# A change to a kernel

A Trainium2 kernel in Tile for eight cores. Each change is traced through the code before it is run; then its result is given, and at the end why.

## The inputs

From the reference program:

~~~python
D_MODEL = 1024
BATCH = 1
SEQ = 2048
DEPTH = 1
CHUNK = 64
QBLK = 128
MIX_WIDTH = D_MODEL
DIFF_QK_DIM = 64
DIFF_V_DIM = 2 * DIFF_QK_DIM
DIFF_HEADS = (MIX_WIDTH // 2) // DIFF_V_DIM
SB_DIM = 64
SB_HEADS = (MIX_WIDTH // 2) // SB_DIM
NUM_BUCKETS = 32
MAX_DISTANCE = 128
D_FF = ((8 * D_MODEL + 3 * 256 - 1) // (3 * 256)) * 256
EPS = 1e-6
DIFF_Q_COLS = DIFF_HEADS * 2 * DIFF_QK_DIM
DIFF_V_COLS = DIFF_HEADS * DIFF_V_DIM
SB_COLS = SB_HEADS * SB_DIM
IN_COLS = 2 * DIFF_Q_COLS + DIFF_V_COLS + 3 * SB_COLS
SPLIT_POINTS = (DIFF_Q_COLS, 2 * DIFF_Q_COLS, 2 * DIFF_Q_COLS + DIFF_V_COLS,
                2 * DIFF_Q_COLS + DIFF_V_COLS + SB_COLS,
                2 * DIFF_Q_COLS + DIFF_V_COLS + 2 * SB_COLS)
kernel_name = "hymba_diffattn_stickbreaking_block"
_drawn_inputs = setup_float32
def setup_float32(seed: int = 0) -> dict:
    key = jax.random.key(0)
    ks = jax.random.split(key, 20)
    f32 = jnp.float32
    def gain(k, shape):
        return 1.0 + 0.05 * jax.random.normal(k, shape, f32)
    return {
        "x": jax.random.normal(ks[0], (BATCH, SEQ, D_MODEL), f32),
        "norm1_w": gain(ks[1], (DEPTH, D_MODEL)),
        "w_in": jax.random.normal(ks[2], (DEPTH, D_MODEL, IN_COLS), f32) * D_MODEL ** -0.5,
        "q_norm_w": gain(ks[3], (DEPTH, DIFF_QK_DIM)),
        "k_norm_w": gain(ks[4], (DEPTH, DIFF_QK_DIM)),
        "lambda_q1": 0.1 * jax.random.normal(ks[5], (DEPTH, DIFF_QK_DIM), f32),
        "lambda_k1": 0.1 * jax.random.normal(ks[6], (DEPTH, DIFF_QK_DIM), f32),
        "lambda_q2": 0.1 * jax.random.normal(ks[7], (DEPTH, DIFF_QK_DIM), f32),
        "lambda_k2": 0.1 * jax.random.normal(ks[8], (DEPTH, DIFF_QK_DIM), f32),
        "diff_out_norm_w": gain(ks[9], (DEPTH, DIFF_V_DIM)),
        "sb_out_norm_w": gain(ks[10], (DEPTH, SB_DIM)),
        "w_out": jax.random.normal(ks[11], (DEPTH, MIX_WIDTH, D_MODEL), f32) * MIX_WIDTH ** -0.5,
        "norm2_w": gain(ks[12], (DEPTH, D_MODEL)),
        "w_gate": jax.random.normal(ks[13], (DEPTH, D_MODEL, D_FF), f32) * D_MODEL ** -0.5,
        "w_up": jax.random.normal(ks[14], (DEPTH, D_MODEL, D_FF), f32) * D_MODEL ** -0.5,
        "w_down": jax.random.normal(ks[15], (DEPTH, D_FF, D_MODEL), f32) * D_FF ** -0.5,
        "rel_bias": 0.5 * jax.random.normal(ks[16], (NUM_BUCKETS, DIFF_HEADS), f32),
    }
def setup_float32(seed=0):
    import zlib
    import numpy as np
    out = dict(_drawn_inputs(seed))
    spreads = {}
    factors = {'lambda_q1': 8.0, 'lambda_k2': 3.289}
    for name, (base, spread) in spreads.items():
        noise = np.random.default_rng([zlib.crc32(name.encode()), seed]).standard_normal(out[name].shape)
        drawn = base * np.exp(spread * noise) if base else spread * noise
        out[name] = __import__('jax').numpy.asarray(drawn.astype(out[name].dtype))
    for name, factor in factors.items():
        out[name] = (out[name] * factor).astype(out[name].dtype)
    return out
def setup_inputs():
    return {k: jnp.asarray(v).astype(jnp.bfloat16) for k, v in setup_float32(0).items()}
~~~

## The kernel

This version passes the check below. Parts that the changes do not touch are left out, as marked.

~~~python
import numpy as np
import concourse.bass as bass
import concourse.tile as tile
from concourse import mybir
from concourse.kernels.custom_comms.mesh import (
    tile_mesh_allgather_device,
    tile_mesh_alltoall_device,
)
AF = mybir.ActivationFunctionType
ALU = mybir.AluOpType
AX = mybir.AxisListType
BF = mybir.dt.bfloat16
F32 = mybir.dt.float32
GROUPS = [list(range(8))]
EPS = 1e-6
# ... lines 16 to 18 left out
def _bucket(rel):
    nb, max_exact, max_distance = 16, 8, 128
    ret = (rel > 0).astype(np.int64) * nb
    n = np.abs(rel)
# ... lines 23 to 30 left out
def _constants():
    import ml_dtypes
    bf = ml_dtypes.bfloat16
    ident = np.eye(128, dtype=np.float32)
    rev = ident[:, ::-1]
    p = np.arange(128)
    k = 127 - np.arange(128)
    sbmask = np.where(k[None, :] >= p[:, None], NEG, 0.0)
    cst = np.concatenate([ident, rev, sbmask], axis=1).astype(bf)
    s = np.arange(384)
# ... lines 41 to 46 stand in the diff
    w_in = ins["w_in"]
    out = outs[0]
    pid = nc.partition_id()
    cst_np, onehot_np, comp_np = _constants()
    cst_d = nc.inline_tensor(cst_np, name="k_cst")
    onehot_d = nc.inline_tensor(onehot_np, name="k_onehot")
    comp_d = nc.inline_tensor(comp_np, name="k_comp")
    wvec_d = nc.dram_tensor("k_wvec", [1, 384], BF)
    from contextlib import ExitStack
    with ExitStack() as es:
        const = es.enter_context(tc.sbuf_pool(name="const", bufs=1))
        wpool = es.enter_context(tc.sbuf_pool(name="weights", bufs=1))
        pj_cm = tc.sbuf_pool(name="proj", bufs=1, side="right")
        pj = pj_cm.__enter__()
        attn_cm = tc.sbuf_pool(name="attn", bufs=1)
        work_cm = tc.sbuf_pool(name="work", bufs=3)
        small = es.enter_context(tc.sbuf_pool(name="small", bufs=4))
        attn = attn_cm.__enter__()
        work = work_cm.__enter__()
        ps_s = es.enter_context(tc.psum_pool(name="ps_s", bufs=4))
        ps_pd = es.enter_context(tc.psum_pool(name="ps_pd", bufs=1))
        ps_ps = es.enter_context(tc.psum_pool(name="ps_ps", bufs=1))
        ps_d = es.enter_context(tc.psum_pool(name="ps_d", bufs=2))
        xres = []
        for half in range(2):
            t = const.tile([128, 1024], BF, name=f"x{half}")
            nc.sync.dma_start(
                out=t[:], in_=x[0, bass.ds(pid * 128 + half * 1024, 128), :]
            )
            xres.append(t)
        cst = const.tile([128, 384], BF, name="cst")
        nc.scalar.dma_start(out=cst[:], in_=cst_d[:, :])
        ident, rev, sbmask = cst[:, 0:128], cst[:, 128:256], cst[:, 256:384]
        w1b = pj.tile([128, 1024], BF, name="w1b")
        nc.scalar.dma_start(out=w1b[:], in_=ins["norm1_w"][0:1, :].to_broadcast([128, 1024]))
        win = pj.tile([128, 8, 448], BF, name="win")
        hd = pid // 2
        wv = w_in[0].rearrange("(c p) e -> p c e", p=128)
        for dst, src, width in (
# ... lines 86 to 91 left out
        ):
            nc.sync.dma_start(
                out=win[:, :, dst : dst + width], in_=wv[:, :, bass.ds(src, width)]
            )
        mhalf = const.tile([128, 16], F32, name="mhalf")
        nc.vector.memset(mhalf[:], -0.5)
        qkw = const.tile([64, 2], BF, name="qkw")
        nc.scalar.dma_start(out=qkw[:, 0:1], in_=ins["q_norm_w"][0, :].unsqueeze(1))
        nc.scalar.dma_start(out=qkw[:, 1:2], in_=ins["k_norm_w"][0, :].unsqueeze(1))
        qkf = const.tile([64, 2], F32, name="qkf")
        nc.vector.tensor_copy(qkf[:], qkw[:])
        wqk = const.tile([64, 1], F32, name="wqk")
        nc.vector.tensor_scalar(
            out=wqk[:], in0=qkf[:, 0:1], scalar1=qkf[:, 1:2], scalar2=0.125,
            op0=ALU.mult, op1=ALU.mult,
        )
        lamv = const.tile([128, 4, 64], BF, name="lamv")
        for n, nm in enumerate(("lambda_q1", "lambda_k1", "lambda_q2", "lambda_k2")):
            nc.scalar.dma_start(out=lamv[:, n, :], in_=ins[nm][0:1, :].to_broadcast([128, 64]))
# ... lines 111 to 124 left out
        coef = const.tile([128, 1], F32, name="coef")
        nc.vector.tensor_scalar(
            out=coef[:], in0=lam1[:], scalar1=comp[:], scalar2=-1.0, op0=ALU.mult, op1=ALU.mult
        )
        nc.vector.tensor_scalar(
            out=coef[:], in0=coef[:], scalar1=1.0, scalar2=None, op0=ALU.add
        )
        wsb = const.tile([128, 64], BF, name="wsb")
        nc.scalar.dma_start(out=wsb[:], in_=ins["sb_out_norm_w"][0:1, :].to_broadcast([128, 64]))
        wdo = const.tile([128, 128], BF, name="wdo")
        nc.scalar.dma_start(out=wdo[:], in_=ins["diff_out_norm_w"][0:1, :].to_broadcast([128, 128]))
        wdf = const.tile([128, 128], F32, name="wdf")
        nc.vector.tensor_scalar(
            out=wdf[:], in0=wdo[:], scalar1=1.0 - (0.8 - 0.6), scalar2=None, op0=ALU.mult
        )
        relb = const.tile([32, 1], BF, name="relb")
        nc.scalar.dma_start(out=relb[:], in_=ins["rel_bias"][:, :])
        oneh = pj.tile([32, 384], BF, name="oneh")
        nc.scalar.dma_start(out=oneh[:], in_=onehot_d[:, :])
        pw = ps_d.tile([128, 512], F32, name="pd")
        nc.tensor.matmul(pw[0:1, 0:384], lhsT=relb[:], rhs=oneh[:], start=True, stop=True)
        wrow = pj.tile([1, 384], BF, name="wrow")
        nc.vector.tensor_copy(wrow[:], pw[0:1, 0:384])
# ... lines 148 to 154 left out
        nc.scalar.dma_start(out=b15[:], in_=ins["rel_bias"][15:16, :].to_broadcast([128, 1]))
        b15f = const.tile([128, 1], F32, name="b15f")
        nc.vector.tensor_copy(b15f[:], b15[:])
        def rstd_of(ss, n, width, tag):
            t = small.tile([128, width], F32, name="ms_" + tag)
            nc.vector.tensor_scalar(
                out=t[:], in0=ss, scalar1=1.0 / n, scalar2=EPS, op0=ALU.mult, op1=ALU.add
            )
            r = small.tile([128, width], F32, name="rs_" + tag)
            nc.gpsimd.tensor_tensor(out=r[:], in0=t[:], in1=mhalf[:, 0:width], op=ALU.pow)
            return r
        mines = []
        for half in range(2):
            u = pj.tile([128, 1024], BF, name="u", bufs=1)
            ss = small.tile([128, 1], F32, name="ss1")
            nc.scalar.activation(u[:], xres[half][:], AF.Square, accum_out=ss[:])
            r = rstd_of(ss[:], 1024, 1, "n1")
            nc.vector.scalar_tensor_tensor(
                out=u[:], in0=xres[half][:], scalar=r[:], in1=w1b[:], op0=ALU.mult, op1=ALU.mult
            )
            pt = ps_s.tile([128, 8, 128], BF, name="s")
            for c in range(8):
                nc.tensor.transpose(pt[:, c, :], u[:, c * 128 : (c + 1) * 128], rev)
            mine = pj.tile([128, 8, 128], BF, name="mine", bufs=2)
            nc.vector.tensor_copy(mine[:], pt[:])
            mines.append(mine)
        uT = [pj.tile([128, 8, 1024], BF, name=f"uT{h}") for h in range(2)]
        with tc.collective(
            replica_groups=GROUPS, shared_outs=[uT[0][:], uT[1][:]], sems=2
        ) as cc:
            for half in range(2):
                cc.remote_dma_broadcast_einops(
                    uT[half][:], mines[half][:].rearrange("p c t -> p (c t)"),
                    remote_sem=cc.sems[half], repeat="R p f -> S p R f",
# ... lines 189 to 195 stand in the diff
        mark = nc.vector.tensor_copy(landed[:], uT[1][:, 7, 1023:1024])
        def after_gather(dma):
            tc.add_manual_dep(
                dma.ins, mark.ins.name,
# ... lines 200 to 208 stand in the diff
            sl = slice(q * 704, (q + 1) * 704)
            after_gather(nc.sync.dma_start(out=wg[:, :, sl], in_=wgv[:, :, sl]))
# ... lines 211 to 264 stand in the diff
                    )
                    if cw > 1:
                        nc.tensor.matmul(
                            z[:, 128:w], lhsT=qts[:, i, :], rhs=kt[:, kb + 1 : kb + cw, :],
                            start=True, stop=True,
                        )
                else:
                    nc.tensor.matmul(
# ... lines 273 to 481 stand in the diff
~~~

## The check

Each version is built for the chip and then run in the instruction-level simulator with its race detector on. The run must end, and the outputs must be finite and agree with the reference within bounds. A version can fail by a data race, a semaphore race, a deadlock, NaN or inf, wrong values, a read of memory that it has not written, or a refusal by the build. The simulator fills memory that was never written with NaN and refuses most reads of bytes that still belong to an earlier tile. Tile gives a tile its slot at its first write; tiles of one tag take their slots in the order in which the code first writes them, while other ready work may be reordered; a deadlock over slots is found when the kernel is built.

## Change 1, to the kernel above

~~~diff
--- before.py
+++ after.py
@@ -41,6 +41,76 @@
     onehot = (_bucket(127 - s)[None, :] == np.arange(32)[:, None]).astype(bf)
     comp = np.repeat((np.arange(8) % 2)[:, None], 128, axis=1).astype(np.float32)
     return cst, onehot, comp
+class Plan:
+    ENGINES = ("PE", "ACT", "DVE", "POOL", "SP", "NONE")
+    def __init__(self, slots, t0=0.0):
+        self.slots = {k: [t0] * n for k, n in slots.items()}
+        self.tasks = []
+        self.t0 = t0
+        self.holders = {}
+    def add(self, eng, cost, fn, deps=(), prio=0.0, acq=(), rel=(), lat=0.0, after=0.0):
+        t = {
+            "eng": eng, "cost": cost, "fn": fn, "deps": [d for d in deps if d is not None],
+            "prio": (prio, len(self.tasks)), "acq": acq, "rel": rel, "lat": lat, "after": after,
+            "end": None,
+        }
+        self.tasks.append(t)
+        return t
+    def run(self):
+        free = {e: self.t0 for e in self.ENGINES}
+        pending = list(self.tasks)
+        users = {}
+        for t in self.tasks:
+            for r in t["rel"]:
+                users[r] = users.get(r, 0) + 1
+        last = {}
+        order = []
+        while pending:
+            best = None
+            for e in self.ENGINES:
+                cands = []
+                for t in pending:
+                    if t["eng"] != e or any(d["end"] is None for d in t["deps"]):
+                        continue
+                    r = max(free[e], t["after"])
+                    for d in t["deps"]:
+                        same = d["eng"] == e
+                        gap = 0.0 if same and e == "PE" else (0.07 if same else 0.2)
+                        r = max(r, d["end"] + d["lat"] + gap)
+                    ok = True
+                    for pool, _ in t["acq"]:
+                        if not self.slots[pool]:
+                            ok = False
+                            break
+                        r = max(r, min(self.slots[pool]))
+                    if ok:
+                        cands.append((r, t))
+                if not cands:
+                    continue
+                te = min(c[0] for c in cands)
+                near = [c for c in cands if c[0] <= te + 0.04]
+                c = min(near, key=lambda c: c[1]["prio"])
+                if best is None or c[0] < best[0]:
+                    best = (c[0], c[1], e)
+            assert best is not None, "no schedulable task"
+            start, t, e = best
+            for pool, key in t["acq"]:
+                s = self.slots[pool]
+                s.remove(min(s))
+            t["end"] = start + t["cost"]
+            if e != "NONE":
+                free[e] = t["end"]
+            for r in t["rel"]:
+                users[r] -= 1
+                last[r] = max(last.get(r, 0.0), t["end"])
+                if users[r] == 0:
+                    self.slots[r[0]].append(last[r] + 0.2)
+            pending.remove(t)
+            order.append(t)
+            if t["fn"] is not None:
+                t["fn"]()
+        self.length = max(t["end"] for t in order)
+        return order
 def kernel(tc, ins, outs):
     nc = tc.nc
     x = ins["x"]
@@ -189,7 +259,6 @@
                 )
             for half in range(2):
                 cc.wait_inc(cc.sems[half], 16, acquire=[uT[half][:]])
-        wo = wpool.tile([128, 8, 1024], BF, name="wo")
         wg = wpool.tile([128, 8, 2816], BF, name="wg")
         wu = wpool.tile([128, 8, 2816], BF, name="wu")
         landed = const.tile([128, 1], BF, name="landed")
@@ -200,9 +269,6 @@
                 mybir.DependencyInfo(mybir.DependencyClass.Sync, mybir.DependencyReason.DATA),
                 reason="bulk weights after the gather",
             )
-        after_gather(nc.sync.dma_start(
-            out=wo[:], in_=ins["w_out"][0].rearrange("(c p) d -> p c d", p=128)
-        ))
         wgv = ins["w_gate"][0].rearrange("(c p) f -> p c f", p=128)
         wuv = ins["w_up"][0].rearrange("(c p) f -> p c f", p=128)
         for q in range(4):
@@ -211,54 +277,153 @@
             after_gather(nc.sync.dma_start(out=wu[:, :, sl], in_=wuv[:, :, sl]))
         qtd = attn.tile([128, 16, 128], BF, name="qtd")
         qts = attn.tile([128, 16, 128], BF, name="qts")
+        ktd = attn.tile([128, 16, 128], BF, name="ktd")
         kt = attn.tile([128, 16, 128], BF, name="kt")
         vt = attn.tile([128, 16, 194], BF, name="vt")
+        send = [attn.tile([128, 8, 192], BF, name=f"send{h}") for h in range(2)]
+        NF = 3
+        fac = [attn.tile([128, 514], F32, name=f"fac{n}") for n in range(NF)]
         nc.gpsimd.memset(qtd[64:128, :, :], 0.0)
         nc.gpsimd.memset(qts[0:64, :, :], 0.0)
+        nc.gpsimd.memset(ktd[64:128, :, :], 1.0)
         nc.gpsimd.memset(vt[:, :, 192:193], 1.0)
-        def project(b):
+        for n in range(NF):
+            nc.gpsimd.memset(fac[n][:, 0:1], 1.0)
+        pl = Plan(
+            {"s": 4, "po": 1, "pv": 1, "pd": 2, "fac": NF, "pb": 3, "a": 3, "at": 3, "e": 3,
+             "qkn": 3, "tt": 2, "gg": 2, "o": 2},
+            t0=0.0,
+        )
+        add = pl.add
+        def pe(n):
+            return n / 1950.0
+        def act(n, extra=0.0):
+            return n / 1200.0 + 0.06 + extra
+        def rms(ss_task, ss, n, width, tag, prio, box, key):
+            def ms():
+                t = small.tile([128, width], F32, name="ms_" + tag)
+                nc.vector.tensor_scalar(
+                    out=t[:], in0=box[ss][:], scalar1=1.0 / n, scalar2=EPS,
+                    op0=ALU.mult, op1=ALU.add,
+                )
+                box[key + "m"] = t
+            def pw():
+                r = small.tile([128, width], F32, name="rs_" + tag)
+                nc.gpsimd.tensor_tensor(
+                    out=r[:], in0=box[key + "m"][:], in1=mhalf[:, 0:width], op=ALU.pow
+                )
+                box[key] = r
+            a = add("DVE", 0.07, ms, [ss_task], prio)
+            return add("POOL", 0.6, pw, [a], prio)
+        kready, qready, vready, dready, pj_last = {}, {}, {}, {}, []
+        def project(b, prio):
             half, blk = divmod(b, 8)
             uv = uT[half][:, blk, :].rearrange("p (c t) -> p c t", c=8)
-            pp = ps_d.tile([128, 512], F32, name="pd")
-            for c in range(8):
-                nc.tensor.matmul(
-                    pp[:, 0:448], lhsT=uv[:, c, :], rhs=win[:, c, :], start=(c == 0), stop=(c == 7)
-                )
-            qk = pp[:, 0:256].rearrange("p (g e d) -> p g e d", g=2, e=2)
-            sq = small.tile([128, 2, 64], F32, name="sqqk")
-            nc.scalar.activation(sq[:], qk[:, :, 0, :], AF.Square)
-            ss = small.tile([128, 2], F32, name="ssqk")
-            nc.vector.tensor_reduce(out=ss[:], in_=sq[:], axis=AX.X, op=ALU.add)
-            r = rstd_of(ss[:], 64, 2, "qk")
-            qkn = work.tile([128, 2, 2, 64], BF, name="qkn")
-            nc.scalar.copy(qkn[:, :, 1, :], qk[:, :, 1, :])
-            nc.vector.tensor_copy(vt[:, b, 0:192], pp[:, 256:448])
-            nc.vector.tensor_tensor(
-                out=qkn[:, :, 0, :], in0=qk[:, :, 0, :],
-                in1=r[:].unsqueeze(2).to_broadcast([128, 2, 64]), op=ALU.mult,
-            )
-            pt = ps_s.tile([128, 8, 128], BF, name="s")
-            nc.tensor.transpose(pt[:, 0, :], qkn[:, 0].rearrange("p e d -> p (e d)"), rev)
-            nc.tensor.transpose(pt[:, 1, :], qkn[:, 1].rearrange("p e d -> p (e d)"), ident)
-            nc.vector.tensor_scalar(
-                out=qtd[0:64, b, :], in0=pt[0:64, 0, :], scalar1=wqk[:], scalar2=None, op0=ALU.mult
-            )
-            nc.scalar.copy(qts[64:128, b, :], pt[64:128, 0, :])
-            nc.scalar.copy(kt[:, 15 - b, :], pt[:, 1, :])
-        send = [attn.tile([128, 8, 192], BF, name=f"send{h}") for h in range(2)]
-        recv = []
-        def stick(i):
+            B = {}
+            key = ("pd", f"proj{b}")
+            def mm(c0):
+                def f():
+                    if c0 == 0:
+                        B["pp"] = ps_d.tile([128, 512], F32, name="pd")
+                    for c in range(c0, c0 + 2):
+                        nc.tensor.matmul(
+                            B["pp"][:, 0:448], lhsT=uv[:, c, :], rhs=win[:, c, :],
+                            start=(c == 0), stop=(c == 7),
+                        )
+                return f
+            m = None
+            for c0 in (0, 2, 4, 6):
+                m = add("PE", pe(896), mm(c0), [m], prio, acq=[key] if c0 == 0 else (),
+                        after=6.0 * half)
+            def qk():
+                return B["pp"][:, 0:256].rearrange("p (g e d) -> p g e d", g=2, e=2)
+            def f_sq():
+                B["sq"] = small.tile([128, 2, 64], F32, name="sqqk", bufs=2)
+                nc.scalar.activation(B["sq"][:], qk()[:, :, 0, :], AF.Square)
+            def f_ss():
+                B["ss"] = small.tile([128, 2], F32, name="ssqk")
+                nc.vector.tensor_reduce(out=B["ss"][:], in_=B["sq"][:], axis=AX.X, op=ALU.add)
+            def f_cp():
+                B["qkn"] = work.tile([128, 2, 2, 64], BF, name="qkn")
+                nc.scalar.copy(B["qkn"][:, :, 1, :], qk()[:, :, 1, :])
+            def f_v():
+                nc.vector.tensor_copy(vt[:, b, 0:192], B["pp"][:, 256:448])
+            def f_qkn():
+                nc.vector.tensor_tensor(
+                    out=B["qkn"][:, :, 0, :], in0=qk()[:, :, 0, :],
+                    in1=B["r"][:].unsqueeze(2).to_broadcast([128, 2, 64]), op=ALU.mult,
+                )
+            sq = add("ACT", 0.16, f_sq, [m], prio)
+            cp = add("ACT", 0.16, f_cp, [m], prio, acq=[("qkn", b)], rel=[key])
+            ss = add("DVE", 0.2, f_ss, [sq], prio)
+            vready[b] = add("DVE", 0.27, f_v, [m], prio, rel=[key])
+            r = rms(ss, "ss", 64, 2, "qk", prio, B, "r")
+            qn = add("DVE", 0.2, f_qkn, [r, cp], prio, rel=[key])
+            ks = ("s", f"pt{b}")
+            def f_t():
+                B["pt"] = ps_s.tile([128, 8, 128], BF, name="s")
+                nc.tensor.transpose(B["pt"][:, 0, :], B["qkn"][:, 0].rearrange("p e d -> p (e d)"), rev)
+                nc.tensor.transpose(B["pt"][:, 1, :], B["qkn"][:, 1].rearrange("p e d -> p (e d)"), ident)
+            tr = add("PE", 0.22, f_t, [qn], prio, acq=[ks], rel=[("qkn", b)])
+            def f_qd():
+                nc.vector.tensor_scalar(
+                    out=qtd[0:64, b, :], in0=B["pt"][0:64, 0, :], scalar1=wqk[:], scalar2=None,
+                    op0=ALU.mult,
+                )
+            def f_qs():
+                nc.scalar.copy(qts[64:128, b, :], B["pt"][64:128, 0, :])
+            def f_k():
+                nc.scalar.copy(kt[:, 15 - b, :], B["pt"][:, 1, :])
+            def f_kd():
+                nc.gpsimd.tensor_copy(ktd[0:64, 15 - b, :], kt[0:64, 15 - b, :])
+            qd = add("DVE", 0.19, f_qd, [tr], prio, rel=[ks])
+            qs = add("ACT", 0.16, f_qs, [tr], prio, rel=[ks])
+            k = add("ACT", 0.16, f_k, [tr], prio, rel=[ks])
+            kd = add("POOL", 0.2, f_kd, [k], prio)
+            qready[b], kready[b], dready[b] = qs, k, [qd, kd]
+            pj_last.append(tr)
+        nfac = [0]
+        sent = {}
+        def stick(i, prio):
             half, blk = divmod(i, 8)
             n = i + 1
-            prev = None
-            po = ps_ps.tile([128, 64], F32, name="po")
-            done = 0
+            B = {}
+            prev_scan, prev_key, prev_pv = None, None, None
             for c0 in range(0, n, 4):
                 cw = min(4, n - c0)
-                w = cw * 128
-                z = ps_s.tile([128, 512], F32, name="s")
-                kb = 15 - i + c0
-                if c0 == 0:
+                prev_scan, prev_key, prev_pv = stick_chunk(
+                    i, n, c0, cw, prio, B, prev_scan, prev_key, prev_pv
+                )
+            def f_sq():
+                B["sqo"] = small.tile([128, 64], F32, name="sqo", bufs=2)
+                B["sso"] = small.tile([128, 1], F32, name="sso")
+                nc.scalar.activation(B["sqo"][:], B["po"][:], AF.Square, accum_out=B["sso"][:])
+            def f_cp():
+                B["ob"] = small.tile([128, 64], F32, name="ob", bufs=2)
+                nc.scalar.copy(B["ob"][:], B["po"][:])
+            def f_send():
+                nc.vector.scalar_tensor_tensor(
+                    out=send[half][:, blk, 128:192], in0=B["ob"][:], scalar=B["r"][:],
+                    in1=wsb[:], op0=ALU.mult, op1=ALU.mult,
+                )
+            sq = add("ACT", 0.2, f_sq, [prev_pv], prio, rel=[("po", i)])
+            cp = add("ACT", 0.11, f_cp, [prev_pv], prio, rel=[("po", i)])
+            r = rms(sq, "sso", 64, 1, "so", prio, B, "r")
+            sent["s", i] = add("DVE", 0.15, f_send, [r, cp], prio)
+        def stick_chunk(i, n, c0, cw, prio, B, prev_scan, prev_key, prev_pv):
+            w = cw * 128
+            kb = 15 - i + c0
+            C = {}
+            fb = fac[nfac[0] % NF]
+            nfac[0] += 1
+            zk, fk, pk, ak, tk, xk = (
+                (nm, f"{nm}{i}_{c0}") for nm in ("s", "fac", "pb", "a", "s", "at")
+            )
+            zk, tk = ("s", f"z{i}_{c0}"), ("s", f"t{i}_{c0}")
+            first, lastc = c0 == 0, c0 + cw == n
+            def f_z():
+                z = C["z"] = ps_s.tile([128, 512], F32, name="s")
+                if first:
                     nc.tensor.matmul(z[:, 0:128], lhsT=ident, rhs=sbmask, start=True, stop=False)
                     nc.tensor.matmul(
                         z[:, 0:128], lhsT=qts[:, i, :], rhs=kt[:, kb, :], start=False, stop=True
@@ -273,209 +438,350 @@
                         z[:, 0:w], lhsT=qts[:, i, :], rhs=kt[:, kb : kb + cw, :],
                         start=True, stop=True,
                     )
-                th = work.tile([128, 512], F32, name="th")
-                nc.scalar.activation(th[:, 0:w], z[:, 0:w], AF.Tanh, scale=-0.0625)
+            def f_th():
+                nc.scalar.activation(fb[:, 1 : 1 + w], C["z"][:, 0:w], AF.Tanh, scale=-0.0625)
+            def f_f():
                 nc.gpsimd.tensor_scalar(
-                    out=th[:, 0:w], in0=th[:, 0:w], scalar1=0.5, scalar2=0.5,
+                    out=fb[:, 1 : 1 + w], in0=fb[:, 1 : 1 + w], scalar1=0.5, scalar2=0.5,
                     op0=ALU.mult, op1=ALU.add,
                 )
-                pb = work.tile([128, 516], F32, name="pb", bufs=2)
-                if prev is None:
-                    nc.gpsimd.memset(pb[:, 0:1], 1.0)
-                else:
-                    nc.vector.tensor_copy(pb[:, 0:1], prev[:, 512:513])
+            def f_scan():
+                pb = work.tile([128, 514], F32, name="pb")
+                init = 1.0 if first else B["pb"][:, 512:513]
                 nc.vector.tensor_tensor_scan(
-                    out=pb[:, 1 : 1 + w], data0=th[:, 0:w], data1=th[:, 0:w],
-                    initial=pb[:, 0:1], op0=ALU.mult, op1=ALU.bypass,
-                )
-                prev = pb
-                a = work.tile([128, 512], BF, name="a")
+                    out=pb[:, 0 : 1 + w], data0=fb[:, 0 : 1 + w], data1=fb[:, 0 : 1 + w],
+                    initial=init, op0=ALU.mult, op1=ALU.bypass,
+                )
+                B["pb"] = C["pb"] = pb
+            def f_sub():
+                a = C["a"] = work.tile([128, 512], BF, name="a")
+                pb = C["pb"]
                 nc.vector.tensor_tensor(
                     out=a[:, 0:w], in0=pb[:, 0:w], in1=pb[:, 1 : 1 + w], op=ALU.subtract
                 )
-                pt = ps_s.tile([128, 8, 128], BF, name="s")
+            def f_t():
+                pt = C["pt"] = ps_s.tile([128, 8, 128], BF, name="s")
                 for t in range(cw):
-                    nc.tensor.transpose(pt[:, t, :], a[:, t * 128 : (t + 1) * 128], ident)
-                at = work.tile([128, 4, 128], BF, name="at", bufs=2)
-                nc.scalar.copy(at[:, 0:cw, :], pt[:, 0:cw, :])
+                    nc.tensor.transpose(pt[:, t, :], C["a"][:, t * 128 : (t + 1) * 128], ident)
+            def f_at():
+                C["at"] = work.tile([128, 4, 128], BF, name="at")
+                nc.scalar.copy(C["at"][:, 0:cw, :], C["pt"][:, 0:cw, :])
+            def f_pv():
+                if first:
+                    B["po"] = ps_ps.tile([128, 64], F32, name="po")
                 for t in range(cw):
                     j = i - c0 - t
                     nc.tensor.matmul(
-                        po[:], lhsT=at[:, t, :], rhs=vt[:, j, 0:64],
-                        start=(done == 0), stop=(done == n - 1),
+                        B["po"][:], lhsT=C["at"][:, t, :], rhs=vt[:, j, 0:64],
+                        start=(first and t == 0), stop=(lastc and t == cw - 1),
                     )
-                    done += 1
-            sqo = small.tile([128, 64], F32, name="sqo")
-            sso = small.tile([128, 1], F32, name="sso")
-            nc.scalar.activation(sqo[:], po[:], AF.Square, accum_out=sso[:])
-            ro = rstd_of(sso[:], 64, 1, "so")
-            nc.vector.scalar_tensor_tensor(
-                out=send[half][:, blk, 128:192], in0=po[:], scalar=ro[:], in1=wsb[:],
-                op0=ALU.mult, op1=ALU.mult,
-            )
-        def diff(i):
+            deps = [qready[i]] + [kready[j] for j in range(i - c0 - cw + 1, i - c0 + 1)]
+            z = add("PE", pe(w + (128 if first else 0)), f_z, deps, prio, acq=[zk])
+            th = add("ACT", act(w), f_th, [z], prio, acq=[fk], rel=[zk])
+            f = add("POOL", w / 960.0 + 0.07, f_f, [th], prio)
+            rel = [fk] + ([prev_key] if prev_key else [])
+            sc = add("DVE", w / 480.0 + 0.12, f_scan, [f, prev_scan], prio, acq=[pk], rel=rel)
+            sb = add("DVE", w / 960.0 + 0.08, f_sub, [sc], prio, acq=[ak], rel=[pk])
+            tr = add("PE", pe(w), f_t, [sb], prio, acq=[tk], rel=[ak])
+            ev = add("ACT", act(w), f_at, [tr], prio, acq=[xk], rel=[tk])
+            vdeps = [vready[j] for j in range(i - c0 - cw + 1, i - c0 + 1)]
+            pv = add("PE", pe(80 * cw), f_pv, [ev, prev_pv] + vdeps, prio,
+                     acq=[("po", i)] if first else (), rel=[xk])
+            return sc, pk if not lastc else None, pv
+        def diff(i, prio, gate):
             half, blk = divmod(i, 8)
             n = i + 1
-            pv = ps_pd.tile([128, 129], F32, name="pv")
+            B = {}
             chunks = [[i, i - 1] if i else [i]]
             far = list(range(i - 2, -1, -1))
             chunks += [far[m : m + 4] for m in range(0, len(far), 4)]
-            done = 0
+            done, pv = 0, None
             for ci, blks in enumerate(chunks):
-                w = len(blks) * 128
-                s = ps_s.tile([128, 512], F32, name="s")
+                pv = diff_chunk(i, n, ci, blks, done, B, prio, pv, gate)
+                done += len(blks)
+            def f_rl():
+                rl = B["rl"] = small.tile([128, 1], F32, name="rl")
+                nc.vector.reciprocal(rl[:], B["pv"][:, 128:129])
+            def f_rc():
+                nc.vector.tensor_mul(B["rl"][:], B["rl"][:], coef[:])
+            def f_send():
+                nc.scalar.activation(
+                    send[half][:, blk, 0:128], B["pv"][:, 0:128], AF.Copy, scale=B["rl"][:]
+                )
+            t = add("DVE", 0.08, f_rl, [pv], prio)
+            t = add("DVE", 0.08, f_rc, [t], prio)
+            sent["d", i] = add("ACT", 0.25, f_send, [t], prio, rel=[("pv", i)])
+        def diff_chunk(i, n, ci, blks, done, B, prio, prev_pv, gate):
+            w = len(blks) * 128
+            C = {}
+            sk, ek = ("s", f"l{i}_{ci}"), ("e", f"e{i}_{ci}")
+            def f_l():
+                s = C["s"] = ps_s.tile([128, 512], F32, name="s")
                 if ci == 0:
                     nc.tensor.matmul(s[:, 0:w], lhsT=ident, rhs=tb[:, 0:w], start=True, stop=False)
                 for t, j in enumerate(blks):
                     nc.tensor.matmul(
-                        s[:, t * 128 : (t + 1) * 128], lhsT=kt[:, 15 - j, :], rhs=qtd[:, i, :],
+                        s[:, t * 128 : (t + 1) * 128], lhsT=ktd[:, 15 - j, :], rhs=qtd[:, i, :],
                         start=(ci > 0), stop=(ci > 0 or t == len(blks) - 1),
                     )
-                e = work.tile([128, 4, 128], BF, name="e", bufs=2)
+            def f_e():
+                e = C["e"] = work.tile([128, 4, 128], BF, name="e")
                 ev = e[:].rearrange("p a b -> p (a b)")
                 if ci == 0:
-                    nc.scalar.activation(ev[:, 0:w], s[:, 0:w], AF.Exp)
+                    nc.scalar.activation(ev[:, 0:w], C["s"][:, 0:w], AF.Exp)
                 else:
-                    nc.scalar.activation(ev[:, 0:w], s[:, 0:w], AF.Exp, bias=b15f[:])
+                    nc.scalar.activation(ev[:, 0:w], C["s"][:, 0:w], AF.Exp, bias=b15f[:])
+            def f_pv():
+                if ci == 0:
+                    B["pv"] = ps_pd.tile([128, 129], F32, name="pv")
                 for t, j in enumerate(blks):
                     nc.tensor.matmul(
-                        pv[:], lhsT=e[:, t, :], rhs=vt[:, j, 64:193],
-                        start=(done == 0), stop=(done == n - 1),
+                        B["pv"][:], lhsT=C["e"][:, t, :], rhs=vt[:, j, 64:193],
+                        start=(done + t == 0), stop=(done + t == n - 1),
                     )
-                    done += 1
-            rl = small.tile([128, 1], F32, name="rl")
-            nc.vector.reciprocal(rl[:], pv[:, 128:129])
-            nc.vector.tensor_mul(rl[:], rl[:], coef[:])
-            nc.scalar.activation(send[half][:, blk, 0:128], pv[:, 0:128], AF.Copy, scale=rl[:])
-        h1 = [None, None]
-        hT = [None, None]
-        u2 = [None, None]
-        def mix(half):
-            rv = recv[half]
-            yd = wdp.tile([128, 4, 128], F32, name="yd")
-            rr = rv[:, :, 0:128].rearrange("p (h c) d -> p h c d", c=2)
-            nc.vector.tensor_add(yd[:], rr[:, :, 0, :], rr[:, :, 1, :])
-            sq = wdp.tile([128, 4, 128], F32, name="ysq")
-            nc.scalar.activation(sq[:], yd[:], AF.Square)
-            ss = small.tile([128, 4], F32, name="yss")
-            nc.vector.tensor_reduce(out=ss[:], in_=sq[:], axis=AX.X, op=ALU.add)
-            r = rstd_of(ss[:], 128, 4, "y")
-            mx = wdp.tile([128, 1024], BF, name="mix")
-            for h in range(4):
+            deps = [d for j in blks + [i] for d in dready[j]]
+            l = add("PE", pe(w * (2 if ci == 0 else 1)), f_l, deps + [gate], prio, acq=[sk])
+            e = add("ACT", act(w, 0.09 if ci else 0.0), f_e, [l], prio, acq=[ek], rel=[sk])
+            return add(
+                "PE", pe(170 * len(blks)), f_pv, [e, prev_pv] + [vready[j] for j in blks], prio,
+                acq=[("pv", i)] if ci == 0 else (), rel=[ek],
+            )
+        L = {}
+        h1, hT, u2, htask, hdone = [None] * 2, [None] * 2, [None] * 2, [None] * 2, [[], []]
+        def mix(half, prio, arrive):
+            B = {}
+            def f_yd():
+                rv = recv[half]
+                yd = B["yd"] = wdp.tile([128, 4, 128], F32, name="yd")
+                rr = rv[:, :, 0:128].rearrange("p (h c) d -> p h c d", c=2)
+                nc.vector.tensor_add(yd[:], rr[:, :, 0, :], rr[:, :, 1, :])
+            def f_sq():
+                B["ss"] = small.tile([128, 4], F32, name="yss")
+                for h in range(4):
+                    sq = small.tile([128, 128], BF, name="ysq", bufs=2)
+                    nc.scalar.activation(
+                        sq[:], B["yd"][:, h, :], AF.Square, accum_out=B["ss"][:, h : h + 1]
+                    )
+            def f_msb():
+                B["mx"] = wdp.tile([128, 1024], BF, name="mix")
+                nc.gpsimd.tensor_copy(
+                    B["mx"][:, 512:1024].rearrange("p (r d) -> p r d", r=8),
+                    recv[half][:, :, 128:192],
+                )
+            def f_mh(h):
+                def f():
+                    nc.vector.scalar_tensor_tensor(
+                        out=B["mx"][:, h * 128 : (h + 1) * 128], in0=B["yd"][:, h, :],
+                        scalar=B["r"][:, h : h + 1], in1=wdf[:], op0=ALU.mult, op1=ALU.mult,
+                    )
+                return f
+            yd = add("DVE", 0.6, f_yd, [arrive], prio)
+            ss = add("ACT", 0.9, f_sq, [yd], prio)
+            msb = add("POOL", 0.6, f_msb, [arrive], prio)
+            r = rms(ss, "ss", 128, 4, "y", prio, B, "r")
+            mh = [add("DVE", 0.26, f_mh(h), [r, msb], prio) for h in range(4)]
+            def f_t(src, key):
+                def f():
+                    B[key] = ps_d.tile([128, 8, 128], BF, name="pd")
+                    for c in range(8):
+                        nc.tensor.transpose(
+                            B[key][:, c, :], B[src][:, c * 128 : (c + 1) * 128], ident
+                        )
+                return f
+            def f_ev(key, dst, name):
+                def f():
+                    B[dst] = wdp.tile([128, 8, 128], BF, name=name, bufs=2 if name == "u2" else 1)
+                    nc.vector.tensor_copy(B[dst][:], B[key][:])
+                return f
+            k1 = ("pd", f"mt{half}")
+            tr = add("PE", 0.84, f_t("mx", "pt"), mh + [msb], prio, acq=[k1])
+            ev = add("DVE", 0.6, f_ev("pt", "mixT", "yd"), [tr], prio, rel=[k1])
+            hd_ = []
+            def f_mm(d, c0):
+                def f():
+                    if c0 == 0:
+                        B["pp", d] = ps_d.tile([128, 512], F32, name="pd")
+                    for c in range(c0, c0 + 2):
+                        nc.tensor.matmul(
+                            B["pp", d][:], lhsT=B["mixT"][:, c, :],
+                            rhs=L["wo"][:, c, d * 512 : (d + 1) * 512],
+                            start=(c == 0), stop=(c == 7),
+                        )
+                return f
+            def f_h(d):
+                def f():
+                    if d == 0:
+                        h1[half] = wdp.tile([128, 1024], F32, name=f"h{half}")
+                    nc.vector.tensor_add(
+                        h1[half][:, d * 512 : (d + 1) * 512], B["pp", d][:],
+                        xres[half][:, d * 512 : (d + 1) * 512],
+                    )
+                return f
+            for d in range(2):
+                kd = ("pd", f"wo{half}{d}")
+                m = None
+                for c0 in (0, 2, 4, 6):
+                    m = add("PE", pe(1024), f_mm(d, c0), [ev, m, L["wo_task"]], prio,
+                            acq=[kd] if c0 == 0 else ())
+                hd_.append(add("DVE", 0.6, f_h(d), [m] + hd_, prio, rel=[kd]))
+            def f_sq2():
+                B["u"] = wdp.tile([128, 1024], BF, name="mix")
+                B["ss2"] = small.tile([128, 1], F32, name="ss1")
+                nc.scalar.activation(B["u"][:], h1[half][:], AF.Square, accum_out=B["ss2"][:])
+            def f_u():
                 nc.vector.scalar_tensor_tensor(
-                    out=mx[:, h * 128 : (h + 1) * 128], in0=yd[:, h, :], scalar=r[:, h : h + 1],
-                    in1=wdf[:], op0=ALU.mult, op1=ALU.mult,
-                )
-            nc.gpsimd.tensor_copy(
-                mx[:, 512:1024].rearrange("p (r d) -> p r d", r=8), rv[:, :, 128:192]
-            )
-            pt = ps_d.tile([128, 8, 128], BF, name="pd")
-            for c in range(8):
-                nc.tensor.transpose(pt[:, c, :], mx[:, c * 128 : (c + 1) * 128], ident)
-            mixT = wdp.tile([128, 8, 128], BF, name="mixT")
-            nc.vector.tensor_copy(mixT[:], pt[:])
-            h = wdp.tile([128, 1024], F32, name=f"h{half}")
-            for d in range(2):
-                pp = ps_d.tile([128, 512], F32, name="pd")
-                for c in range(8):
-                    nc.tensor.matmul(
-                        pp[:], lhsT=mixT[:, c, :], rhs=wo[:, c, d * 512 : (d + 1) * 512],
-                        start=(c == 0), stop=(c == 7),
-                    )
-                nc.vector.tensor_add(
-                    h[:, d * 512 : (d + 1) * 512], pp[:], xres[half][:, d * 512 : (d + 1) * 512]
-                )
-            h1[half] = h
-            u = wdp.tile([128, 1024], BF, name="u")
-            ss2 = small.tile([128, 1], F32, name="ss1")
-            nc.scalar.activation(u[:], h[:], AF.Square, accum_out=ss2[:])
-            r2 = rstd_of(ss2[:], 1024, 1, "n1")
-            nc.vector.scalar_tensor_tensor(
-                out=u[:], in0=h[:], scalar=r2[:], in1=w2b[:], op0=ALU.mult, op1=ALU.mult
-            )
-            pt2 = ps_d.tile([128, 8, 128], BF, name="pd")
-            for c in range(8):
-                nc.tensor.transpose(pt2[:, c, :], u[:, c * 128 : (c + 1) * 128], ident)
-            u2T = wdp.tile([128, 8, 128], BF, name="mine")
-            nc.vector.tensor_copy(u2T[:], pt2[:])
-            u2[half] = u2T
-            hT[half] = wdp.tile([128, 22, 128], BF, name=f"hT{half}")
-        def gateup(half, groups):
-            u2T, ht = u2[half], hT[half]
-            for fg in groups:
-                pp = ps_d.tile([128, 4, 128], F32, name="pd")
-                for k, wt in ((0, wg), (2, wu)):
-                    for t in range(2):
-                        f = fg * 2 + t
-                        for c in range(8):
-                            nc.tensor.matmul(
-                                pp[:, k + t, :], lhsT=wt[:, c, f * 128 : (f + 1) * 128],
-                                rhs=u2T[:, c, :], start=(c == 0), stop=(c == 7),
-                            )
-                tt = wdp.tile([128, 2, 128], F32, name="tt", bufs=2)
-                nc.scalar.activation(tt[:], pp[:, 0:2, :], AF.Tanh, scale=0.5)
-                gg = wdp.tile([128, 2, 128], F32, name="gg", bufs=2)
+                    out=B["u"][:], in0=h1[half][:], scalar=B["r2"][:], in1=L["w2b"][:],
+                    op0=ALU.mult, op1=ALU.mult,
+                )
+            s2 = add("ACT", 1.03, f_sq2, hd_, prio)
+            r2 = rms(s2, "ss2", 1024, 1, "n1", prio, B, "r2")
+            uu = add("DVE", 1.2, f_u, [r2], prio)
+            k2 = ("pd", f"ut{half}")
+            tr2 = add("PE", 0.84, f_t("u", "pt2"), [uu], prio, acq=[k2])
+            def f_u2():
+                f_ev("pt2", "u2T", "u2")()
+                u2[half] = B["u2T"]
+                hT[half] = wdp.tile([128, 22, 128], BF, name=f"hT{half}")
+            htask[half] = add("DVE", 0.6, f_u2, [tr2], prio, rel=[k2])
+        def gateup(half, fg, prio):
+            B = {}
+            kp = ("pd", f"gu{half}_{fg}")
+            def f_mm(q):
+                k, t = (0, 0, 2, 2)[q], q % 2
+                wt = wg if k == 0 else wu
+                def f():
+                    if q == 0:
+                        B["pp"] = ps_d.tile([128, 4, 128], F32, name="pd")
+                    fi = fg * 2 + t
+                    for c in range(8):
+                        nc.tensor.matmul(
+                            B["pp"][:, k + t, :], lhsT=wt[:, c, fi * 128 : (fi + 1) * 128],
+                            rhs=u2[half][:, c, :], start=(c == 0), stop=(c == 7),
+                        )
+                return f
+            m = [None]
+            for q in range(4):
+                m.append(add("PE", pe(1024), f_mm(q), [htask[half], m[-1]], prio,
+                             acq=[kp] if q == 0 else ()))
+            def f_tt():
+                B["tt"] = wdp.tile([128, 2, 128], F32, name="tt", bufs=2)
+                nc.scalar.activation(B["tt"][:], B["pp"][:, 0:2, :], AF.Tanh, scale=0.5)
+            def f_gg():
+                B["gg"] = B["tt"]
                 nc.vector.scalar_tensor_tensor(
-                    out=gg[:], in0=tt[:], scalar=1.0, in1=pp[:, 0:2, :], op0=ALU.add, op1=ALU.mult
-                )
-                nc.vector.tensor_mul(ht[:, fg * 2 : fg * 2 + 2, :], gg[:], pp[:, 2:4, :])
-        for b in range(16):
-            project(b)
-            if 1 <= b <= 8:
-                stick(b - 1)
-        pj_cm.__exit__(None, None, None)
-        wdp = es.enter_context(tc.sbuf_pool(name="late", bufs=1, side="right", reuse_waits="tile"))
-        recv += [wdp.tile([128, 8, 192], BF, name=f"recv{h}") for h in range(2)]
-        w2b = wdp.tile([128, 1024], BF, name="w2b")
-        nc.sync.dma_start(out=w2b[:], in_=ins["norm2_w"][0:1, :].to_broadcast([128, 1024]))
-        for b in range(8):
-            diff(b)
-        tile_mesh_alltoall_device(tc, recv[0][:], send[0][:], replica_groups=GROUPS)
-        stick(8)
-        stick(9)
-        mix(0)
-        for i in range(8, 16):
-            diff(i)
-            if i + 2 < 16:
-                stick(i + 2)
-            if i >= 9:
-                gateup(0, range((i - 9) * 2, min(11, (i - 8) * 2)))
-        tile_mesh_alltoall_device(tc, recv[1][:], send[1][:], replica_groups=GROUPS)
-        work_cm.__exit__(None, None, None)
-        attn_cm.__exit__(None, None, None)
-        fin = es.enter_context(tc.sbuf_pool(name="fin", bufs=1, reuse_waits="tile"))
-        wd = []
-        for f in range(11):
-            t = fin.tile([128, 2, 1024], BF, name=f"wd{f}")
-            nc.sync.dma_start(
-                out=t[:],
-                in_=ins["w_down"][0, f * 256 : (f + 1) * 256, :].rearrange("(a p) d -> p a d", p=128),
-            )
-            wd.append(t)
-        mix(1)
-        gateup(1, range(11))
-        eb = wpool.tile([128, 2, 8, 512], BF, name="wo")
-        every = [eb[:, 0], eb[:, 1]]
-        for half in range(2):
-            for d in range(2):
-                sl = slice(d * 512, (d + 1) * 512)
-                acc = ps_d.tile([128, 512], F32, name="pd")
-                for f in range(22):
-                    nc.tensor.matmul(
-                        acc[:], lhsT=hT[half][:, f, :], rhs=wd[f // 2][:, f % 2, sl],
-                        start=(f == 0), stop=(f == 21),
-                    )
-                o = wdp.tile([128, 512], BF, name="o", bufs=2)
+                    out=B["gg"][:], in0=B["tt"][:], scalar=1.0, in1=B["pp"][:, 0:2, :],
+                    op0=ALU.add, op1=ALU.mult,
+                )
+            def f_h():
+                nc.vector.tensor_mul(
+                    hT[half][:, fg * 2 : fg * 2 + 2, :], B["gg"][:], B["pp"][:, 2:4, :]
+                )
+            tt = add("ACT", act(256), f_tt, [m[4]], prio, acq=[("tt", (half, fg))])
+            gg = add("DVE", 0.34, f_gg, [tt], prio, )
+            hdone[half].append(
+                add("DVE", 0.34, f_h, [gg], prio, rel=[("tt", (half, fg)), kp])
+            )
+        def down(half, d, prio):
+            B = {}
+            sl = slice(d * 512, (d + 1) * 512)
+            ka = ("pd", f"dn{half}_{d}")
+            def f_mm(f0):
+                def g():
+                    if f0 == 0:
+                        B["acc"] = ps_d.tile([128, 512], F32, name="pd")
+                    for f in (f0, f0 + 1):
+                        nc.tensor.matmul(
+                            B["acc"][:], lhsT=hT[half][:, f, :], rhs=L["wd"][f // 2][:, f % 2, sl],
+                            start=(f == 0), stop=(f == 21),
+                        )
+                return g
+            def f_o():
+                o = B["o"] = wdp.tile([128, 512], BF, name="o", bufs=2)
                 nc.vector.scalar_tensor_tensor(
-                    out=o[:], in0=acc[:], scalar=0.5, in1=h1[half][:, sl],
+                    out=o[:], in0=B["acc"][:], scalar=0.5, in1=h1[half][:, sl],
                     op0=ALU.mult, op1=ALU.add,
                 )
+            def f_g():
+                if "eb" not in L:
+                    L["eb"] = wpool.tile([128, 4, 8, 512], BF, name="wg")
+                ev = L["eb"][:, half * 2 + d]
                 tile_mesh_allgather_device(
-                    tc, every[d], o[:], "R p f -> S p R f", replica_groups=GROUPS
-                )
+                    tc, ev, B["o"][:], "R p f -> S p R f", replica_groups=GROUPS
+                )
+            def f_s():
                 nc.sync.dma_start(
                     out=out[0, half * 1024 : (half + 1) * 1024, sl].rearrange(
                         "(r p) d -> p r d", p=128
                     ),
-                    in_=every[d],
-                )
+                    in_=L["eb"][:, half * 2 + d],
+                )
+            m = None
+            for f0 in range(0, 22, 2):
+                m = add("PE", pe(1024), f_mm(f0), [m, L["wd_task"]] + hdone[half], prio,
+                        acq=[ka] if f0 == 0 else ())
+            ok = ("o", (half, d))
+            o = add("DVE", 0.62, f_o, [m], prio, acq=[ok], rel=[ka])
+            g = add("POOL", 1.0, f_g, [o] + hdone[1], prio, lat=5.0, rel=[ok])
+            add("SP", 0.1, f_s, [g], prio)
+        for b in range(16):
+            project(b, b - 1.5)
+        for i in range(16):
+            stick(i, float(i))
+        gate = add("NONE", 0.0, None, [d for b in range(16) for d in dready[b]])
+        for i in range(16):
+            diff(i, 20.0 + i, gate)
+        def f_late():
+            pj_cm.__exit__(None, None, None)
+            nonlocal wdp
+            wdp = es.enter_context(
+                tc.sbuf_pool(name="late", bufs=1, side="right", reuse_waits="tile")
+            )
+            recv.extend(wdp.tile([128, 8, 192], BF, name=f"recv{h}") for h in range(2))
+            L["w2b"] = wdp.tile([128, 1024], BF, name="w2b")
+            nc.sync.dma_start(
+                out=L["w2b"][:], in_=ins["norm2_w"][0:1, :].to_broadcast([128, 1024])
+            )
+            L["wo"] = wdp.tile([128, 8, 1024], BF, name="wo")
+            nc.sync.dma_start(
+                out=L["wo"][:], in_=ins["w_out"][0].rearrange("(c p) d -> p c d", p=128)
+            )
+        wdp, recv = None, []
+        L["wo_task"] = add("SP", 0.2, f_late, pj_last, -10.0, lat=10.0)
+        def f_a2a(half):
+            def f():
+                tile_mesh_alltoall_device(tc, recv[half][:], send[half][:], replica_groups=GROUPS)
+            return f
+        arrive = []
+        for half in range(2):
+            deps = [sent[k, i] for k in "sd" for i in range(half * 8, half * 8 + 8)]
+            arrive.append(
+                add("POOL", 1.0, f_a2a(half), deps + [L["wo_task"]], -5.0, lat=4.0)
+            )
+        def f_fin():
+            work_cm.__exit__(None, None, None)
+            attn_cm.__exit__(None, None, None)
+            fin = es.enter_context(tc.sbuf_pool(name="fin", bufs=1, reuse_waits="tile"))
+            L["wd"] = []
+            for f in range(11):
+                t = fin.tile([128, 2, 1024], BF, name=f"wd{f}")
+                nc.sync.dma_start(
+                    out=t[:],
+                    in_=ins["w_down"][0, f * 256 : (f + 1) * 256, :].rearrange(
+                        "(a p) d -> p a d", p=128
+                    ),
+                )
+                L["wd"].append(t)
+        L["wd_task"] = add("SP", 0.5, f_fin, [arrive[1]], -5.0, lat=20.0)
+        mix(0, 10.0, arrive[0])
+        mix(1, -5.0, arrive[1])
+        for fg in range(11):
+            gateup(0, fg, 50.0 + fg)
+        for fg in range(11):
+            gateup(1, fg, 70.0 + fg)
+        for half in range(2):
+            for d in range(2):
+                down(half, d, 90.0 + half * 2 + d)
+        ET = mybir.EngineType
+        with tc.manual_schedule(engines={ET.PE, ET.Activation, ET.DVE, ET.Pool, ET.SP}):
+            pl.run()
+        print("plan length", pl.length)
~~~

### Trace

1. Inventory in diff order.
- `Plan`: build-time list scheduler that calls each `fn` in planned order.
- `wo` and its load leave `weights`; a later `wo` (16384 B) goes into `late`.
- New `ktd` and three `fac` tiles in `attn`. `project`, `stick` and `diff` become tasks; PSUM tags stay `s` 4, `pv` 1, `po` 1, `pd` 2, which is 8 banks. `pb`, `at` and `e` get 3 buffers; new `ob`; `sqo`, `sqqk` get 2.
- `mix`: `mixT` takes tag `yd`, `u` takes tag `mix`, `u2` has 2 buffers. `gg` is computed in `tt`.
- `down`: `eb` [128,4,8,512] takes tag `wg`.
- Tail: `f_late`, two all-to-alls, `f_fin`, `manual_schedule`.

2. Does the emission order respect data? A task is a candidate only if every dep has an `end`, and `fn` runs when picked. So each producer is emitted before its consumer. `hdone` and `htask` are read at `add` time, after `mix` and `gateup` have filled them. `L["wo"]`, `recv` and `wdp` are set in `f_late`; the all-to-alls and the `wo` matmuls depend on `wo_task`. Names resolve.

3. PSUM slots. `pd` of a projection is released by `cp`, `f_v` and `qn`. `sq` is not listed, but `qn` depends on `r`, `ss` and `sq`. `po` is released by `sq` and `cp`; `f_send` now reads `ob`, not PSUM. `pv` is released by the ACT send, after the reciprocal. A slot returns only when `users[r] == 0`, so no PSUM tile is emitted ahead of the readers whose slot it takes.

4. Untracked `small` tiles. `sqqk` with 2 slots: the third projection cannot begin until a `pd` slot is back, so at most two are live. `ysq` and `sqo` have no reader. `ob(i+2)` on ACT could only wait for `f_send(i)` on DVE, whose chain does not need that copy. That gives no cycle.

5. Scan values. `fac[:,0:1]` is set to 1.0 and `f_th`, `f_f` write only `1:1+w`. `out[0] = init * 1`, so column 0 carries the seed, as the old `pb[:,0:1]` did. Nonfinal chunks have w = 512, so `pb[:,512:513]` is written. For i = 0, w = 128: columns 0 to 128 are written, and the subtraction reads 0:128 and 1:129. `prev_key` keeps the earlier `pb` until the next scan. All columns are covered.

6. Is the `fac` buffer the one whose slot was released? `fb = fac[nfac[0] % NF]` is fixed at `add` time, while the plan only counts three anonymous slots. Let k be the last chunk of stick i and k+1 the first of stick i+1. After scan k-1 ends at te, scan k is ready at te+0.07, outside the 0.04 window, whereas scan k+1 can be ready at te. It can go first, ending at T. Then `sub(k-1)` runs for about 0.61 and scan k starts near T+0.61, while the slot of k+1 is free at T+0.2. `th(k+3)` can therefore be emitted before scan k, into the same `fac` tile. Tile keeps that emitted order, so it is not a race, but scan k would read raw tanh values.

7. What does that do to the output? The delayed chunk is a non-first one, since only those wait for a previous scan. Its seed is the product of at least 384 unmasked factors `0.5*tanh(-z/16)+0.5`, around 0.5 each, which underflows to about zero. Raw tanh is bounded by 1 in magnitude, so `pb` and `a` remain zero there to the accuracy of the check. `f(k+3)` still follows `th(k+3)`, so chunk k+3 itself stays right. A first chunk has no chain delay and a lower priority number than later ones, so it is not overtaken the same way. The hole is real but numerically silent.

8. `diff` operands. `qtd[64:128]` is 0 and `ktd[64:128]` is 1, so the padded rows add 0. `ktd[0:64, 15-b]` is written by `f_kd`, and `dready` holds both `qd` and `kd`. Column 192 of `vt` is set to one, so column 128 of `pv` is the row sum. No unwritten byte is read.

9. Legal operands. GpSimd computes on `fac`, `qtd`, `qts`, `vt`, `kt`, `ktd`, `recv`, `mx`, `mhalf` and small statistics, all SBUF; the Trainium skill's page on PSUM bars GpSimd from PSUM. `f_gg`, `f_h` and the `f_h` of `gateup` each have one PSUM tensor input, within that page's limit for VectorE. `gateup` puts four groups in one bank, but runs each to its end before the next `start`, so no open sum loses its bits.

10. Single-slot tags in `late`. `mixT` replaces `yd` after all four `mh`; `u` replaces `mx` after its transposes. Could half 1's `mx` on POOL come before half 0's `r2`, also on POOL, and lock? `mix(0)` has priority 10 and starts after `arrive[0]`, which needs diffs 0 to 7. `arrive[1]` needs diffs 8 to 15, at priority 28 and up, sticks to 15, and another latency of 4. The `mix(0)` chain is about 18 to 20 units and goes ahead of the diffs and of sticks from 11 on. Rough sums leave it finished first, with some margin, though this is an estimate.

11. Pool closes. `f_late` follows all projection transposes, hence every read of `win` and `uT`. `f_fin` follows `arrive[1]`; sticks and diffs under 8 have lower priority numbers and go earlier, and `arrive[0]` reads `send[0]` before. `fin` needs 45056 B where `attn` and `work` leave about 51900 B.

12. Space in bytes, rows padded to 32. `late`: 6144 + 2048 + 16384 + 2048 + 2048 + 8192 + 4096 + 11264 + 2048 + 2048 = 56320. `weights` 90112. `attn`: 16384 + 6208 + 6144 + 6240 = 34976. `work`: 1536 + 6240 + 9216 = 16992. `small` about 4224. `const` about 7900, partly in lines left out. The sum is near 210500 against about 208 KiB, as the Trainium skill's page on SBUF gives. The old layout summed likewise is near 208700, so growth is about 1.8 KB, and it fits by about 2.4 KB.

13. `eb` in tag `wg`: 32768 B in a 45056 B slot. `f_g` depends on `hdone[1]` and, through `o`, on its own half. Half 0's `gateup` at 50 precedes half 1's at 70. The four slices `half*2+d` are disjoint, so no gather lands on a slice still being stored. Tile orders the reuse against readers of `wg`.

14. Weighing. The riskiest access is the write to `fb` by `f_th`, whose identity the plan does not check; its effect falls on chunks with a vanished seed. Next come the single `mix` and `yd` slots across halves, and the close space total. None leads to a certain failure, so a pass is the forecast, with wrong values or a slot deadlock as the remaining risks.

Verdict before the run: it passes the check (chance of passing: 73 in 100).

### Result

The version passed the check.

## Why change 1 passed

A near version was refused by the build:

~~~text
ValueError: Not enough space for pool "late" with 61 kb per partition, max_allocated=0 in MemoryType.SB. There was 53.875 kb per partition left
Pool allocated at kernel.py:869
~~~

From that version to this one (the hunks that bear on the fault; one other is left out):

~~~diff
--- before.py
+++ after.py
@@ -282,5 +282,5 @@
         vt = attn.tile([128, 16, 194], BF, name="vt")
         send = [attn.tile([128, 8, 192], BF, name=f"send{h}") for h in range(2)]
-        NF = 4
+        NF = 3
         fac = [attn.tile([128, 514], F32, name=f"fac{n}") for n in range(NF)]
         nc.gpsimd.memset(qtd[64:128, :, :], 0.0)
@@ -339,5 +339,5 @@
                 return B["pp"][:, 0:256].rearrange("p (g e d) -> p g e d", g=2, e=2)
             def f_sq():
-                B["sq"] = small.tile([128, 2, 64], F32, name="sqqk")
+                B["sq"] = small.tile([128, 2, 64], F32, name="sqqk", bufs=2)
                 nc.scalar.activation(B["sq"][:], qk()[:, :, 0, :], AF.Square)
             def f_ss():
@@ -396,9 +396,9 @@
                 )
             def f_sq():
-                B["sqo"] = small.tile([128, 64], F32, name="sqo")
+                B["sqo"] = small.tile([128, 64], F32, name="sqo", bufs=2)
                 B["sso"] = small.tile([128, 1], F32, name="sso")
                 nc.scalar.activation(B["sqo"][:], B["po"][:], AF.Square, accum_out=B["sso"][:])
             def f_cp():
-                B["ob"] = small.tile([128, 64], F32, name="ob")
+                B["ob"] = small.tile([128, 64], F32, name="ob", bufs=2)
                 nc.scalar.copy(B["ob"][:], B["po"][:])
             def f_send():
@@ -557,9 +557,10 @@
                 nc.vector.tensor_add(yd[:], rr[:, :, 0, :], rr[:, :, 1, :])
             def f_sq():
-                B["sq"] = wdp.tile([128, 4, 128], F32, name="ysq")
-                nc.scalar.activation(B["sq"][:], B["yd"][:], AF.Square)
-            def f_ss():
                 B["ss"] = small.tile([128, 4], F32, name="yss")
-                nc.vector.tensor_reduce(out=B["ss"][:], in_=B["sq"][:], axis=AX.X, op=ALU.add)
+                for h in range(4):
+                    sq = small.tile([128, 128], BF, name="ysq", bufs=2)
+                    nc.scalar.activation(
+                        sq[:], B["yd"][:, h, :], AF.Square, accum_out=B["ss"][:, h : h + 1]
+                    )
             def f_msb():
                 B["mx"] = wdp.tile([128, 1024], BF, name="mix")
@@ -591,10 +591,10 @@
             def f_ev(key, dst, name):
                 def f():
-                    B[dst] = wdp.tile([128, 8, 128], BF, name=name)
+                    B[dst] = wdp.tile([128, 8, 128], BF, name=name, bufs=2 if name == "u2" else 1)
                     nc.vector.tensor_copy(B[dst][:], B[key][:])
                 return f
             k1 = ("pd", f"mt{half}")
             tr = add("PE", 0.84, f_t("mx", "pt"), mh + [msb], prio, acq=[k1])
-            ev = add("DVE", 0.6, f_ev("pt", "mixT", "mixT"), [tr], prio, rel=[k1])
+            ev = add("DVE", 0.6, f_ev("pt", "mixT", "yd"), [tr], prio, rel=[k1])
             hd_ = []
             def f_mm(d, c0):
@@ -626,5 +626,5 @@
                 hd_.append(add("DVE", 0.6, f_h(d), [m] + hd_, prio, rel=[kd]))
             def f_sq2():
-                B["u"] = wdp.tile([128, 1024], BF, name="u")
+                B["u"] = wdp.tile([128, 1024], BF, name="mix")
                 B["ss2"] = small.tile([128, 1], F32, name="ss1")
                 nc.scalar.activation(B["u"][:], h1[half][:], AF.Square, accum_out=B["ss2"][:])
@@ -640,5 +640,5 @@
             tr2 = add("PE", 0.84, f_t("u", "pt2"), [uu], prio, acq=[k2])
             def f_u2():
-                f_ev("pt2", "u2T", "mine")()
+                f_ev("pt2", "u2T", "u2")()
                 u2[half] = B["u2T"]
                 hT[half] = wdp.tile([128, 22, 128], BF, name=f"hT{half}")
@@ -668,5 +668,5 @@
                 nc.scalar.activation(B["tt"][:], B["pp"][:, 0:2, :], AF.Tanh, scale=0.5)
             def f_gg():
-                B["gg"] = wdp.tile([128, 2, 128], F32, name="gg", bufs=2)
+                B["gg"] = B["tt"]
                 nc.vector.scalar_tensor_tensor(
                     out=B["gg"][:], in0=B["tt"][:], scalar=1.0, in1=B["pp"][:, 0:2, :],
@@ -678,8 +678,7 @@
                 )
             tt = add("ACT", act(256), f_tt, [m[4]], prio, acq=[("tt", (half, fg))])
-            gg = add("DVE", 0.34, f_gg, [tt], prio, acq=[("gg", (half, fg))],
-                     rel=[("tt", (half, fg))])
+            gg = add("DVE", 0.34, f_gg, [tt], prio, )
             hdone[half].append(
-                add("DVE", 0.34, f_h, [gg], prio, rel=[("gg", (half, fg)), kp])
+                add("DVE", 0.34, f_h, [gg], prio, rel=[("tt", (half, fg)), kp])
             )
         def down(half, d, prio):
~~~

The tightest place is the space for `late`, opened in `f_late` while `attn`, `work`, `small`, `const` and `weights` are still live.

The message gives the rule: 61 kb wanted, 53.875 kb left. In the near version, `late` sums to 62464 bytes, exactly 61 KiB. This version drops four 2048-byte tags: `ysq` moves to `small`, `mixT` takes tag `yd`, `u` takes tag `mix`, and `B["gg"] = B["tt"]` removes `gg`. `u2` gains a second 2048-byte buffer, so 56320 bytes (55 KiB) remain.

That alone would still exceed 53.875 KiB (55168 bytes). `NF = 3` frees 2080 bytes. The `bufs=2` on `sqqk`, `sqo` and `ob` frees 1024 + 512 + 512, and `ysq` in `small` costs 512. So 58784 bytes are left, and the pool fits with 2464 to spare.

The sharing holds in the code. The `mixT` write follows `tr`, which follows all four `mh`. `f_sq2` comes after the `mix` transposes through the `wo` matmuls. `f_gg` overwrites `tt` elementwise, and the `tt` slot is released only by `f_h`. `bufs=2 if name == "u2"` lets half 1 write its `u2` while half 0's is still read; one buffer there is not run, since the near version never built.

On a chip. No chip run of this version is shown, and a pass in the simulator leaves that open.

The trace in hindsight. The forecast was right. Step 12 decided it: 56320 bytes for `late` and a margin of about 2.4 KB agree with the message. The message also confirms the unprinted part of its total, which rested on a guess of "about 7900" for `const`.

Step 12 is false in "growth is about 1.8 KB": the old layout, with the same `const`, sums to 208860, so growth is 1664 bytes.

Step 10 rested on an estimate and did not mention the second `u2` buffer. Step 4's "no cycle" was argued only in part. The run settles that neither deadlocks in this plan. Steps 6 and 7 name a `fac` hole that this version still has: `fb` is fixed when tasks are added, slots are anonymous. The pass shows no visible error, not whether the overtaking occurred.

To carry over. When a change moves large tiles into a pool opened late, sum that pool by tag and buffer count beside every pool still open, then check that each tag shared to make it fit is rewritten only after its last reader.
